# A change to a kernel

A Trainium2 kernel in raw Bass for eight cores. Each change is traced through the code before it is run; then its result is given, and at the end why.

## The inputs

From the reference program:

~~~python
D_MODEL = 1024
BATCH = 8
SEQ = 2048
DEPTH = 2
CHUNK = 64
N_MIXERS = 2
N_A = (DEPTH + 1) // 2
N_B = DEPTH // 2
GMLP_BLOCK = 128
D_GATE = 2 * D_MODEL
A_GROUPS = 8
A_GROUP_DIM = D_GATE // A_GROUPS
CONV_WIDTH = 3
D_FF = 4 * D_MODEL
LN_EPS = 1e-5
DEEPNORM_ALPHA = (2.0 * DEPTH) ** 0.25
DEEPNORM_BETA = (8.0 * DEPTH) ** -0.25
kernel_name = "hybrid_sgu_shortconv_deepnorm_trunk"
def setup_inputs(seed: int = 0) -> dict:
    key = jax.random.key(seed)
    ks = jax.random.split(key, 20)
    f32 = jnp.float32
    nrm = lambda k, shape, scale: jax.random.normal(k, shape, f32) * scale
    x = jax.random.normal(ks[0], (BATCH, SEQ, D_MODEL), f32)
    ln_g = 1.0 + nrm(ks[1], (DEPTH, 2, D_MODEL), 0.02)
    ln_b = nrm(ks[2], (DEPTH, 2, D_MODEL), 0.02)
    a_w_in = nrm(ks[3], (N_A, D_MODEL, 2 * D_GATE), D_MODEL ** -0.5)
    a_b_in = nrm(ks[4], (N_A, 2 * D_GATE), 0.02)
    a_v_g = 1.0 + nrm(ks[5], (N_A, D_GATE), 0.02)
    a_v_b = nrm(ks[6], (N_A, D_GATE), 0.02)
    a_w_s = nrm(ks[7], (N_A, A_GROUPS, GMLP_BLOCK, GMLP_BLOCK), GMLP_BLOCK ** -0.5)
    a_b_s = 1.0 + nrm(ks[8], (N_A, A_GROUPS, GMLP_BLOCK), 0.02)
    a_w_out = nrm(ks[9], (N_A, D_GATE, D_MODEL), DEEPNORM_BETA * D_GATE ** -0.5)
    a_b_out = nrm(ks[10], (N_A, D_MODEL), 0.02)
    b_w_in = nrm(ks[11], (N_B, D_MODEL, 3 * D_MODEL), D_MODEL ** -0.5)
    b_conv = nrm(ks[12], (N_B, CONV_WIDTH, D_MODEL), CONV_WIDTH ** -0.5)
    b_w_out = nrm(ks[13], (N_B, D_MODEL, D_MODEL), DEEPNORM_BETA * D_MODEL ** -0.5)
    mlp_w1 = nrm(ks[14], (DEPTH, D_MODEL, D_FF), D_MODEL ** -0.5)
    mlp_w2 = nrm(ks[15], (DEPTH, D_FF, D_MODEL), DEEPNORM_BETA * D_FF ** -0.5)
    return {"x": x, "ln_g": ln_g, "ln_b": ln_b,
            "a_w_in": a_w_in, "a_b_in": a_b_in, "a_v_g": a_v_g, "a_v_b": a_v_b,
            "a_w_s": a_w_s, "a_b_s": a_b_s, "a_w_out": a_w_out, "a_b_out": a_b_out,
            "b_w_in": b_w_in, "b_conv": b_conv, "b_w_out": b_w_out,
            "mlp_w1": mlp_w1, "mlp_w2": mlp_w2}
~~~

## The kernel

This version passes the check below. Parts that the changes do not touch are left out, as marked.

~~~python
from contextlib import ExitStack
import itertools
import numpy as np
import concourse.bass as bass
import concourse.mybir as mybir
from concourse.bass_utils import run_bass_kernel_spmd
F32 = mybir.dt.float32
BF16 = mybir.dt.bfloat16
AF = mybir.ActivationFunctionType
ALU = mybir.AluOpType
D = 1024
SEQ = 2048
NB = 8
TH = 1024
NT = TH // 128
ALPHA = float((2.0 * 2) ** 0.25)
# ... lines 17 to 21 left out
def _tblock(w, r0, nr, c0):
    nk = nr // 128
    return w[r0:r0 + nr, c0:c0 + 512].reshape(nk, 128, 512).transpose(1, 0, 2).reshape(128, nk * 512)
def prepare_weights(inp):
# ... lines 26 to 47 left out
    cols = np.zeros((128, 73), np.float32)
    cols[0::32, 72] = 1.0
    b_in = f(inp["a_b_in"])[0]
    cols[:, 0:16] = b_in[:2048].reshape(16, 128).T
    cols[:, 16:32] = f(inp["a_v_g"])[0].reshape(16, 128).T
    cols[:, 32:48] = f(inp["a_v_b"])[0].reshape(16, 128).T
    conv = f(inp["b_conv"])[0]
    for k in range(3):
        cols[:, 48 + k * 8:48 + (k + 1) * 8] = conv[k].reshape(8, 128).T
# ... lines 57 to 66 left out
    return {"wsm": wsm, "wbig": wbig, "cols": cols, "rows": rows, "wsT": wsT}
SM_BASE = {"a_u": 0, "b_in": 16, "w1_0": 24, "w1_1": 56}
BIG_BASE = {"a_v": 0, "a_out": 2, "w2_0": 4, "w2_1": 8, "b_out": 12, "b_in_c": 13, "b_in_h": 14}
NCOLS = 73
NSM = 7
G0 = 7
SM_SEQ = []
# ... lines 74 to 84 left out
SM_AT = {k[:3]: n for n, k in enumerate(SM_SEQ)}
BIG_AT = {k[:3]: n for n, k in enumerate(BIG_SEQ)}
class Tally:
# ... lines 88 to 91 left out
    def done(self, sem, *steps, by=1):
        v = self.count.get(sem, 0) + by
        self.count[sem] = v
        for k in steps:
            self.value[sem, k] = v
        return by
    def at(self, sem, step):
        return 16 if self.known is None else self.known[sem, step]
def f_jobs(n):
    groups = [list(range(G0))] + [list(range(a, min(a + 2, n))) for a in range(G0, n, 2)]
    return [(gi == 0, tb, k, i) for gi, grp in enumerate(groups) for tb in range(2) for k, i in enumerate(grp)]
def build_nc(known=None):
# ... lines 104 to 107 left out
    cols_d = nc.dram_tensor("cols", [128, NCOLS], F32, kind="ExternalInput")
# ... lines 109 to 119 left out
    done, at = tally.done, tally.at
    es = ExitStack()
    with es:
        def sb(name, shape, dt):
            return es.enter_context(nc.sbuf_tensor(name, shape, dt))
        xres = sb("xres", [128, NT, D], F32)
        xT = sb("xT", [128, 8, TH], BF16)
        H = sb("H", [128, 16, TH], BF16)
# ... lines 128 to 137 left out
        ones_bf = sb("ones_bf", [128, 128], BF16)
        ident = sb("ident", [128, 128], BF16)
        cols = sb("cols_sb", [128, NCOLS], F32)
# ... lines 141 to 145 left out
        part = [sb(f"part{i}", [128, 4], F32) for i in range(2)]
# ... lines 147 to 150 left out
        psum = [es.enter_context(nc.psum_tensor(f"ps{i}", [128, 512], F32)) for i in range(8)]
# ... lines 152 to 154 left out
        def S(name):
            if name not in sems:
                sems[name] = es.enter_context(nc.semaphore("s_" + name))
            return sems[name]
        bank_of = {}
# ... lines 160 to 162 left out
        ALL, VB, GB = tuple(range(8)), tuple(range(6)), (6, 7)
# ... lines 164 to 171 left out
        def xb_free(e, h, s, tt):
# ... lines 173 to 180 left out
            else:
                e.wait_ge(S("full"), at("full", ("T",) + old + (1,)))
# ... lines 183 to 198 left out
        def _(e):
            def bank(job, sem, step, ring=ALL):
                n = bank_n.get(ring, 0)
                bank_n[ring] = n + 1
                b = ring[n % len(ring)]
                if bank_emptied[b] is not None:
                    e.wait_ge(S(bank_emptied[b][0]), at(*bank_emptied[b]))
                bank_emptied[b] = (sem, step)
                bank_of[job] = b
                return psum[b]
            def transpose(h, s, tt, ring=ALL):
                xs = xb_slot(h, s, tt)
                if s == 0:
                    e.wait_ge(S("xb_cast"), at("xb_cast", tt))
                else:
                    e.wait_ge(S("xb_act"), at("xb_act", (h, s, tt)))
                for q in range(2):
                    ps = bank(("T", h, s, tt, q), "xT", (h, s, tt, q), ring)
                    for c in range(4):
                        ins = e.matmul(ps[:, c * 128:(c + 1) * 128],
                                       xb[xs][:, (4 * q + c) * 128:(4 * q + c + 1) * 128],
                                       ident[:], start=True, stop=True)
                    ins.then_inc(S("full"), done("full", ("T", h, s, tt, q)))
            def gemm_f(ps, w, tb, *steps):
# ... lines 223 to 228 stand in the diff
                    e.wait_ge(S("ws%d" % slot), at("ws%d" % slot, n))
                return [wsm[slot][:, kc, :] for kc in range(8)]
            def quarter_ready(key, q):
                n = BIG_AT[key]
                e.wait_ge(S("wb%d_%d" % (n % 4, q)), at("wb%d_%d" % (n % 4, q), n))
            def x_ready(h, s, tb):
                if (h, s) == (1, 0):
                    e.wait_ge(S("trx%d" % tb), at("trx%d" % tb, 3))
                    return
                mine = range(4 * tb, 4 * tb + 4)
                by_pe = [tt for tt in mine if not by_dma(h, s, tt)]
                if by_pe:
                    e.wait_ge(S("xT"), at("xT", (h, s, by_pe[-1], 1)))
                for tt in mine:
                    if by_dma(h, s, tt):
                        sem, step = moved_by_dma(h, s, tt)
                        e.wait_ge(S(sem), at(sem, step))
            def gate(h, p, g):
                if g == 0:
                    e.wait_ge(S("vn"), at("vn", (h, 2 * p + 1)))
                ps = bank(("g", h, p, g), "gate", (h, p, 2 * g + 1), GB)
                for j in range(2):
                    c = 2 * g + j
                    for i in range(2):
                        ins = e.matmul(ps[:, (2 * j + i) * 128:(2 * j + i + 1) * 128],
                                       vn(2 * p + i)[:, c * 128:(c + 1) * 128], wsT[:, g, :], start=True, stop=True)
                ins.then_inc(S("full"), done("full", ("g", h, p, g)))
            def open_with_bias(banks, rows):
                for i, ps in enumerate(banks):
# ... lines 258 to 275 stand in the diff
                    if (tt, cb) not in v_bank:
                        for c in range(4):
                            v_bank[tt, c] = bank(("v", h, tt, c), "v", (h, tt, c), VB if (h or tt > 1) else ALL)
                        open_with_bias([v_bank[tt, c] for c in range(4)], bhl[0])
                    key = ("av", h, cb // 2)
                    slot, e0 = BIG_AT[key] % 4, (cb % 2) * 8
                    ps = v_bank[tt, cb]
                    for kc in range(8):
                        if tt == 0 and kc % 4 == 0:
                            quarter_ready(key, (e0 + kc) // 4)
                        ins = e.matmul(ps[:], xT[:, kc, tt * 128:(tt + 1) * 128], wbig[slot][:, e0 + kc, :],
                                       start=False, stop=(kc == 7))
                    ins.then_inc(S("full"), done("full", ("v", h, tt, cb), ("big", BIG_AT[key], tt, cb % 2)))
                    if h == 0 and (tt, cb) == (2, 0):
                        e.wait_ge(S("wsT_clean"), at("wsT_clean", 0))
                        for j in range(2):
                            ps = bank(("b2", j), "bias2", j, GB)
                            for g in range(4):
                                ins = e.matmul(ps[:, g * 128:(g + 1) * 128], ones_bf[:], wsT[:, 4 * j + g, :],
                                               start=True, stop=True)
                            ins.then_inc(S("full"), done("full", ("b2", j)))
                    for p, g in gates_v(tt, cb):
                        gate(h, p, g)
                o_bank = {}
                for tt in range(NT):
                    if tt % 2 == 0:
                        for t, cb in itertools.product((tt, tt + 1), range(2)):
                            o_bank[t, cb] = bank(("ao", h, t, cb), "acc", ("ao", h, t, cb), VB)
                        open_with_bias([o_bank[t, cb] for t in (tt, tt + 1) for cb in range(2)], bhl[1])
                    for cb in range(2):
                        key = ("ao", h, cb)
                        slot = BIG_AT[key] % 4
                        ps = o_bank[tt, cb]
                        for kc in range(16):
                            if tt == 0 and kc % 4 == 0:
                                quarter_ready(key, kc // 4)
                            if cb == 0 and tt % 2 == 0 and kc % 4 == 0:
                                e.wait_ge(S("gated"), at("gated", (h, tt // 2, kc // 2 + 1)))
                            ins = e.matmul(ps[:], H[:, kc, tt * 128:(tt + 1) * 128], wbig[slot][:, kc, :],
                                           start=False, stop=(kc == 15))
                        ins.then_inc(S("full"), done("full", ("ao", h, tt, cb), ("big", BIG_AT[key], tt)))
                        for p, g in gates_o(tt, cb):
                            gate(h, p, g)
            def expand(h, l, g, tb):
                nm1 = "w1b" if l else "w1"
                sn = SM_AT[nm1, h, g]
                w = small(sn, tb == 0)
                ps = bank((nm1, h, g, tb), "relu", (nm1, h, g, tb))
                gemm_f(ps, w, tb, (nm1, h, g, tb), ("sm", sn, tb))
            def last_tile(nm2):
                for q, (c0, n) in enumerate(LAST):
                    slot, o = BIG_AT[nm2, 1, 2 + c0 // 512] % 4, c0 % 512
                    ps = bank((nm2, 1, 1, 7, q), "acc", (nm2, 1, 1, 7, q))
                    for kc in range(16):
                        ins = e.matmul(ps[:, 0:n], H[:, kc, 896:1024], wbig[slot][:, kc, o:o + n],
                                       start=(kc == 0), stop=(kc == 15))
                    ins.then_inc(S("full"), done("full", (nm2, 1, 1, 7, q)))
            def mlp(h, l):
                s = 1 if l == 0 else 3
                nm1, nm2 = ("w1", "w2") if l == 0 else ("w1b", "w2b")
                for fh in range(2):
                    for first, tb, k, i in f_jobs(16):
                        if l == 1 and fh == 0 and first and tb == 0:
                            continue
                        if first and k == 0:
                            x_ready(h, s, tb)
                        expand(h, l, fh * 16 + i, tb)
                        if fh == 0 and first and tb == 0 and k in (1, 4):
                            transpose(h, s, 6 if k == 1 else 7)
                    for tt in range(NT):
# ... lines 346 to 348 left out
                        for cb in range(2):
                            key = (nm2, h, 2 * fh + cb)
                            slot = BIG_AT[key] % 4
                            ps = bank((nm2, h, fh, tt, cb), "acc", (nm2, h, fh, tt, cb))
                            for kc in range(16):
                                if tt == 0 and kc % 4 == 0:
                                    quarter_ready(key, kc // 4)
                                if cb == 0 and tt in (0, 4):
                                    if kc == 0 and fh == 0 and tt == 0:
                                        e.wait_ge(S("sq_act"), at("sq_act", (nm1, h, G0 - 1, 0)))
                                    if kc == 0 and (tt == 4 or fh == 1):
                                        e.wait_ge(S("sq"), at("sq", (nm1, h, fh * 16 + 7, tt // 4)))
                                    if kc == 7 and tt == 0 and fh == 0:
                                        e.wait_ge(S("sq"), at("sq", (nm1, h, 7, 0)))
                                    if kc >= 8:
                                        e.wait_ge(S("sq"), at("sq", (nm1, h, fh * 16 + kc, tt // 4)))
                                ins = e.matmul(ps[:], H[:, kc, tt * 128:(tt + 1) * 128], wbig[slot][:, kc, :],
                                               start=(kc == 0), stop=(kc == 15))
                            ins.then_inc(S("full"), done("full", (nm2, h, fh, tt, cb), ("big", BIG_AT[key], tt)))
            def layer_b(h):
                kc_, kh_, ko_ = ("bc", h, 0), ("bh", h, 0), ("bo", h, 0)
                def from_big(key, dc, first):
                    slot, e0, c0 = BIG_AT[key] % 4, (dc // 4) * 8, (dc % 4) * 128
                    if first:
                        quarter_ready(key, e0 // 4)
                        quarter_ready(key, e0 // 4 + 1)
                    return [wbig[slot][:, e0 + kc, c0:c0 + 128] for kc in range(8)]
                def out_tile(tt):
                    slot = BIG_AT[ko_] % 4
                    for cb in range(2):
                        ps = bank(("bout", h, tt, cb), "acc", ("bout", h, tt, cb))
                        for kc in range(8):
                            if tt == 0 and kc % 4 == 0:
                                quarter_ready(ko_, cb * 2 + kc // 4)
                            if cb == 0 and tt in (0, 4) and kc % 7 == 0:
                                e.wait_ge(S("conv"), at("conv", (h, 6 + kc // 7, tt // 4)))
                            ins = e.matmul(ps[:], H[:, kc, tt * 128:(tt + 1) * 128], wbig[slot][:, cb * 8 + kc, :],
                                           start=(kc == 0), stop=(kc == 7))
                        ins.then_inc(S("full"), done("full", ("bout", h, tt, cb), ("big", BIG_AT[ko_], tt, cb)))
                for tb in range(2):
                    x_ready(h, 2, tb)
                    for dc in range(8):
                        ps = bank(("bc", h, dc, tb), "c_copy", (h, dc, tb))
                        gemm_f(ps, from_big(kc_, dc, tb == 0 and dc % 4 == 0), tb, ("bc", h, dc, tb),
                               ("big", BIG_AT[kc_], dc, tb))
                        ps = bank(("bh", h, dc, tb), "ch", (h, dc, tb))
                        gemm_f(ps, from_big(kh_, dc, tb == 0 and dc % 4 == 0), tb, ("bh", h, dc, tb),
                               ("big", BIG_AT[kh_], dc, tb))
                        sn = SM_AT["b", h, tb * 8 + dc]
                        ps = bank(("bb", h, dc, tb), "conv", (h, dc, tb))
                        gemm_f(ps, small(sn, True), tb, ("bb", h, dc, tb), ("sm", sn, 1))
                        if tb == 1 and dc % 2 == 1:
                            out_tile(dc // 2)
                for tt in range(4, NT):
                    out_tile(tt)
                x_ready(h, 3, 0)
                for i in range(G0):
# ... lines 406 to 414 stand in the diff
                layer_b(h)
                mlp(h, 1)
        @block.scalar
        def _(e):
            t1_free = [None] * 3
            def move_xT(h, s, tt):
                for q in range(2):
                    job = ("T", h, s, tt, q)
                    e.wait_ge(S("full"), at("full", job))
                    e.activation(out=xT[:, 4 * q:4 * q + 4, tt * 128:(tt + 1) * 128],
                                 in_=psum[bank_of[job]][:].rearrange("p (c t) -> p c t", c=4), func=AF.Copy).then_inc(
                        S("xT"), done("xT", (h, s, tt, q)))
            def root(name, h, tt):
                e.wait_ge(S("aggr"), at("aggr", (name, h, tt)))
                e.activation(out=rs[tt % 2][:], in_=mv[tt % 2][:, 1:2], func=AF.Sqrt, bias=EPS).then_inc(
                    S("root"), done("root", (name, h, tt)))
            def cast(h, s, tt, sem, step):
                xs = xb_slot(h, s, tt)
                xb_free(e, h, s, tt)
                e.wait_ge(S(sem), at(sem, step))
                e.activation(out=xb[xs][:], in_=xres[:, tt, :], func=AF.Copy).then_inc(
                    S("xb_act"), done("xb_act", (h, s, tt)))
            def spread(name, h, tt, in_, s, xs, n):
                e.wait_ge(S("mean"), at("mean", (name, h, tt)))
                ins = e.activation(out=xs, in_=in_, func=AF.Square, bias=nmean[tt % 2][:], accum_out=sqs[tt % 2][:])
                ins.then_inc(S("spread"), done("spread", (name, h, tt)))
            def spread_tile(name, h, s, tt):
                xb_free(e, h, s, tt)
                spread(name, h, tt, xres[:, tt, :], s, xb[xb_slot(h, s, tt)][:], D)
                e.wait_ge(S("spread"), at("spread", (name, h, tt)))
# ... lines 445 to 458 stand in the diff
                    if cb == 0 and tt >= 2:
                        e.wait_ge(S("vn"), at("vn", (h, tt - 2)))
                    if cb == 0 and tt == 1 and h == 0:
                        e.wait_ge(S("xb_cast"), at("xb_cast", 7))
                    if cb == 0 and tt == 1 and h == 1:
                        e.wait_ge(S("normed"), at("normed", ("w2b", 0, 7)))
                    e.activation(out=vraw[tt % 2][:, cb * 512:(cb + 1) * 512], in_=psum[bank_of[job]][:],
                                 func=AF.Gelu, accum_out=sums[tt % 2][:, cb:cb + 1]).then_inc(S("v"), done("v", (h, tt, cb)))
                    if cb == 3:
                        if tt == 0 and h == 1:
                            e.wait_ge(S("out1"), at("out1", (0, 7)))
                        if tt >= 6:
                            e.wait_ge(S("full"), at("full", ("g", h, 0, 7)))
                        spread("v", h, tt, vraw[tt % 2], 0, vn(tt), 2048)
                for tt in range(NT):
                    if tt >= 1:
                        cast(h, 1, tt - 1, "normed", ("ao", h, tt - 1))
                    if tt < 7:
                        spread_tile("ao", h, 1, tt)
                    else:
                        root("ao", h, tt)
            def relu(h, l, g, tb, reader):
                job = ("w1b" if l else "w1", h, g, tb)
                ts = len(t1_use) % 3
                t1_use[job] = ts
                e.wait_ge(S("full"), at("full", job))
                if t1_free[ts] is not None:
                    e.wait_ge(S(t1_free[ts][0]), at(*t1_free[ts]))
                e.activation(out=t1[ts][:], in_=psum[bank_of[job]][:], func=AF.Relu).then_inc(
                    S("relu"), done("relu", job))
                t1_free[ts] = (reader, job)
            def square(h, l, i):
                job = ("w1b" if l else "w1", h, i, 0)
                e.wait_ge(S("relu"), at("relu", job))
                e.activation(out=H[:, i, 0:512], in_=t1[t1_use[job]][:], func=AF.Square).then_inc(
                    S("sq_act"), done("sq_act", job))
            def mlp(h, l):
                s = 1 if l == 0 else 3
                nm1, nm2 = ("w1", "w2") if l == 0 else ("w1b", "w2b")
                for fh in range(2):
                    for first, tb, k, i in f_jobs(16):
                        if fh == 0 and first and tb == 0:
                            if l == 1:
                                continue
                            relu(h, l, i, tb, "sq_act")
                            square(h, l, i)
                            if k == 1:
                                move_xT(h, s, 6)
                            if k == 2:
                                cast(h, 1, 7, "normed", ("ao", h, 7))
                            if k == 4:
                                move_xT(h, s, 7)
# ... lines 511 to 518 left out
            def layer_b(h):
                def conv_in(dc, tb):
                    cs = dc % 2
                    e.wait_ge(S("full"), at("full", ("bc", h, dc, tb)))
                    if dc >= 2 or tb == 1:
                        e.wait_ge(S("ch"), at("ch", (h, dc - 2, tb) if dc >= 2 else (h, 6 + dc, 0)))
                    e.activation(out=scrB[0][:, cs * 512:(cs + 1) * 512], in_=psum[bank_of["bc", h, dc, tb]][:],
                                 func=AF.Copy).then_inc(S("c_copy"), done("c_copy", (h, dc, tb)))
                def conv_tap(dc, tb):
# ... lines 528 to 531 left out
                    e.activation(out=scrB[1][:, cs * 512:(cs + 1) * 512], in_=scrA[:, lo:lo + 512], func=AF.Identity,
                                 scale=cols[:, 64 + dc:65 + dc]).then_inc(S("tap"), done("tap", (h, dc, tb)))
# ... lines 534 to 536 left out
                    cast(h, 3, tt, "normed", ("bout", h, tt))
                def expand(i):
                    relu(h, 1, i, 0, "sq_act")
                    square(h, 1, i)
                for tb in range(2):
                    for dc in range(8):
                        conv_in(dc, tb)
                        conv_tap(dc, tb)
                        if tb == 0 and dc == 0:
                            cast(h, 2, 7, "normed", ("w2", h, 7))
                        if tb == 1 and dc % 2 == 1:
                            if dc >= 3:
                                cast_out(dc // 2 - 1)
                            spread_out(dc // 2)
                for tt in range(4, NT):
                    spread_out(tt)
                    cast_out(tt - 1)
                    if tt == 6:
                        expand(0)
                expand(1)
                expand(2)
                move_xT(h, 3, 6)
                expand(3)
                cast_out(7)
                expand(4)
# ... lines 562 to 568 stand in the diff
            for h in range(2):
                layer_a(h)
                mlp(h, 0)
                layer_b(h)
                mlp(h, 1)
        @block.vector
        def _(e):
            def statistics(name, h, tt, src, n, sem, steps):
                s = tt % 2
                for q in range(n):
                    e.wait_ge(S(sem), at(sem, steps[q]))
                    ins = e.bn_stats(st[s][:, q, :], src[:, q * 512:(q + 1) * 512])
                    ins.then_inc(S("stat"), done("stat", (name, h, tt, q)))
                e.wait_ge(S("stat"), at("stat", (name, h, tt, n - 1)))
                e.bn_aggr(mv[s][:], st[s][:, 0:n, :]).then_inc(S("aggr"), done("aggr", (name, h, tt)))
            def inverse(name, h, tt):
                s = tt % 2
                e.wait_ge(S("root"), at("root", (name, h, tt)))
                e.reciprocal(rs[s][:], rs[s][:]).then_inc(S("inv"), done("inv", (name, h, tt)))
            def mean(name, h, tt, n, width):
                s = tt % 2
                sem, step = ("v", (h, tt, 3)) if name == "v" else ("acc", (name, h, tt, 1))
                e.wait_ge(S(sem), at(sem, step))
                e.tensor_scalar(out=part[s][:, 0:n], in0=sums[s][:, 0:n], scalar1=-1.0 / width, scalar2=None,
                                op0=ALU.mult, op1=ALU.add, accum_out=nmean[s][:]).then_inc(
                    S("mean"), done("mean", (name, h, tt)))
            def accumulate(name, step, h, tt, cb, first, summed=False):
                job = step
                e.wait_ge(S("full"), at("full", job))
                z = xres[:, tt, cb * 512:(cb + 1) * 512]
                if summed:
                    ins = e.scalar_tensor_tensor(out=z, in0=z, scalar=ALPHA, in1=psum[bank_of[job]][:],
                                                 op0=ALU.mult, op1=ALU.add, accum_out=sums[tt % 2][:, cb:cb + 1])
                elif first:
                    ins = e.scalar_tensor_tensor(out=z, in0=z, scalar=ALPHA, in1=psum[bank_of[job]][:],
                                                 op0=ALU.mult, op1=ALU.add)
                else:
                    ins = e.tensor_tensor(z, z, psum[bank_of[job]][:], op=ALU.add)
                ins.then_inc(S("acc"), done("acc", job))
# ... lines 608 to 627 left out
            def last_tile(name):
                z, s = xres[:, 7, :], 1
                for q, (c0, n) in enumerate(LAST):
                    job = (name, 1, 1, 7, q)
                    e.wait_ge(S("full"), at("full", job))
                    e.tensor_tensor(z[:, c0:c0 + n], z[:, c0:c0 + n], psum[bank_of[job]][:, 0:n],
                                    op=ALU.add).then_inc(S("acc"), done("acc", job))
                    e.wait_ge(S("acc"), at("acc", job))
                    e.bn_stats(st[s][:, q, :], z[:, c0:c0 + n]).then_inc(S("stat"), done("stat", (name, 1, 7, q)))
                e.wait_ge(S("stat"), at("stat", (name, 1, 7, 2)))
                e.bn_aggr(mv[s][:], st[s][:, 0:3, :]).then_inc(S("aggr"), done("aggr", (name, 1, 7)))
                e.wait_ge(S("aggr"), at("aggr", (name, 1, 7)))
                e.wait_ge(S("out1"), at("out1", (1, 5)))
                for c0 in (0, 512):
                    zc = z[:, c0:c0 + 512]
                    e.scalar_tensor_tensor(out=zc, in0=zc, scalar=mv[s][:, 0:1], in1=lnc[:, 0, c0:c0 + 512],
                                           op0=ALU.subtract, op1=ALU.mult).then_inc(
                        S("centred"), done("centred", (name, 1, 7, c0)))
                    if c0 == 0:
                        inverse(name, 1, 7)
                        e.wait_ge(S("inv"), at("inv", (name, 1, 7)))
                    e.wait_ge(S("centred"), at("centred", (name, 1, 7, c0)))
                    e.scalar_tensor_tensor(out=scrB[1][:, c0:c0 + 512], in0=zc, scalar=rs[s][:],
                                           in1=lnc[:, 1, c0:c0 + 512], op0=ALU.mult, op1=ALU.add).then_inc(
                        S("normed"), done("normed", (name, 1, 7, c0)))
            def lnc_ready(idx, h):
# ... lines 654 to 662 stand in the diff
            def cast_x(tt):
                xs = xb_slot(0, 0, tt)
                e.wait_ge(S("x%d" % tt), at("x%d" % tt, (0, 0)))
                if tt >= 3:
                    e.wait_ge(S("full"), at("full", ("T", 0, 0, tt - 3, 1)))
                e.tensor_copy(xb[xs][:], xres[:, tt, :]).then_inc(S("xb_cast"), done("xb_cast", tt))
            def bias_rows(j):
                src = scrA[:, j * 512:(j + 1) * 512]
                low = scrB[1][:, 0:512]
                high = scrB[0].bitcast(BF16)[:, 0:512]
                for i in range(4):
                    e.wait_ge(S("row%d_%d" % (j, i)), 16)
                e.tensor_copy(high, src).then_inc(S("hl"), done("hl", (j, 0)))
                e.wait_ge(S("hl"), at("hl", (j, 0)))
                e.tensor_copy(low, high).then_inc(S("hl"), done("hl", (j, 1)))
                e.wait_ge(S("hl"), at("hl", (j, 1)))
                e.tensor_tensor(src, src, low, op=ALU.subtract).then_inc(S("hl"), done("hl", (j, 2)))
                e.wait_ge(S("hl"), at("hl", (j, 2)))
                e.tensor_tensor(low, low, src, op=ALU.subtract).then_inc(S("hl"), done("hl", (j, 3)))
                e.wait_ge(S("hl"), at("hl", (j, 3)))
                e.scalar_tensor_tensor(out=bhl[j][:], in0=low, scalar=cols[:, 72:73], in1=src, op0=ALU.mult,
                                       op1=ALU.add).then_inc(S("bhl"), done("bhl", j))
                e.wait_ge(S("bhl"), at("bhl", j))
            def spatial_bias():
                e.wait_ge(S("s_row"), at("s_row", 0))
                for g in range(8):
                    if g % 4 == 0:
                        e.wait_ge(S("full"), at("full", ("b2", g // 4)))
                    for j in range(2):
                        c = 2 * g + j
                        ins = e.scalar_tensor_tensor(
                            out=bias2[:, c, :], in0=psum[bank_of["b2", g // 4]][:, (g % 4) * 128:(g % 4 + 1) * 128],
                            scalar=cols[:, 32 + c:33 + c], in1=lnc[:, 1, g * 128:(g + 1) * 128],
                            op0=ALU.mult, op1=ALU.add)
                    if g % 4 == 3:
                        ins.then_inc(S("bias2"), done("bias2", g // 4))
# ... lines 699 to 710 left out
            def gate(h, p, g):
                ts = gate_n[0] % 3
                gate_n[0] += 1
                job = ("g", h, p, g)
                e.wait_ge(S("full"), at("full", job))
# ... lines 716 to 720 left out
                for j in range(2):
# ... lines 722 to 724 left out
                    e.scalar_tensor_tensor(out=t1[ts][:, sl].rearrange("p (i t) -> p i t", i=2),
                                           in0=psum[bank_of[job]][:, sl].rearrange("p (i t) -> p i t", i=2),
                                           scalar=cols[:, 16 + c:17 + c], in1=b2, op0=ALU.mult,
# ... lines 728 to 733 left out
            def layer_a(h):
                if h == 0:
                    for tt in range(4, NT):
                        cast_x(tt)
                    e.wait_ge(S("cols"), 16)
# ... lines 739 to 745 left out
                for tt, cb in v_jobs(h):
                    if h == 0 and (tt, cb) in ((0, 2), (1, 2)):
                        continue
# ... lines 749 to 780 left out
            def mlp(h, l):
                nm1, nm2 = ("w1", "w2") if l == 0 else ("w1b", "w2b")
                for fh in range(2):
                    for first, tb, k, i in f_jobs(16):
                        g = fh * 16 + i
                        if fh == 0 and first and tb == 0:
                            continue
                        job = (nm1, h, g, tb)
                        hidden = t1[t1_use[job]][:]
                        e.wait_ge(S("relu"), at("relu", job))
                        e.tensor_tensor(H[:, i, tb * 512:(tb + 1) * 512], hidden, hidden,
                                        op=ALU.mult).then_inc(S("sq"), done("sq", job))
# ... lines 793 to 808 left out
            def layer_b(h):
                def conv(dc, tb):
# ... lines 811 to 817 left out
                    e.wait_ge(S("full"), at("full", ("bh", h, dc, tb)))
                    e.wait_ge(S("c_copy"), at("c_copy", (h, dc, tb)))
                    e.tensor_tensor(scrA[:, lo:lo + 512], psum[bank_of["bh", h, dc, tb]][:],
# ... lines 821 to 828 left out
                    e.scalar_tensor_tensor(out=y, in0=scrA[:, lo - 1:lo + 511], scalar=cols[:, 56 + dc:57 + dc], in1=y,
# ... lines 830 to 832 left out
                    e.scalar_tensor_tensor(out=y, in0=scrA[:, lo - 2:lo + 510], scalar=cols[:, 48 + dc:49 + dc], in1=y,
                                           op0=ALU.mult, op1=ALU.add).then_inc(S("tap0"), done("tap0", (h, dc, tb)))
                    e.wait_ge(S("tap0"), at("tap0", (h, dc, tb)))
                    e.wait_ge(S("full"), at("full", ("bb", h, dc, tb)))
                    e.tensor_tensor(H[:, dc, tb * 512:(tb + 1) * 512], psum[bank_of["bb", h, dc, tb]][:], y,
# ... lines 838 to 866 left out
        def _(e):
            def load_small(n):
                slot = n % NSM
                if n >= NSM:
                    e.wait_ge(S("full"), at("full", ("sm", n - NSM, 1)))
# ... lines 872 to 876 left out
            def load_big(n, quarters):
                slot = n % 4
                for q in quarters:
                    if n >= 4:
                        e.wait_ge(S("full"), at("full", last_use(n - 4)))
                    sem = "wb%d_%d" % (slot, q)
                    e.dma_start(out=wbig[slot][:, 4 * q:4 * q + 4, :].rearrange("p a b -> p (a b)"),
                                in_=wbig_ap[BIG_SEQ[n][3]][:, q * 2048:(q + 1) * 2048]).then_inc(
                        S(sem), done(sem, n, by=16))
            def behind(h, s, tt):
                sem, step = moved_by_dma(h, s, tt)
                e.wait_ge(S(sem), at(sem, step))
            def load_smalls(name, h, i0, i1):
                for i in range(i0, i1):
                    load_small(SM_AT[name, h, i])
            gate_n = [0]
            def gate(h, p, g):
                ts = gate_n[0] % 3
                gate_n[0] += 1
                hs = H[:, 2 * g:2 * g + 2, p * 256:(p + 1) * 256]
                e.wait_ge(S("gate"), at("gate", (h, p, 2 * g + 1)))
                e.tensor_tensor(hs, t1[ts][:].rearrange("p (j t) -> p j t", j=2), hs, op=ALU.mult).then_inc(
                    S("gated"), done("gated", (h, p, g)))
            def power(h, tt):
                s = tt % 2
                e.wait_ge(S("var"), at("var", (h, tt)))
                e.tensor_tensor(rs[s][:], var[s][:], mhalf[:], op=ALU.pow).then_inc(
# ... lines 904 to 909 stand in the diff
                    for i in plan:
                        if i == "q":
                            load_big(BIG_AT["av", 0, q // 4], [q % 4])
                            q += 1
                        else:
                            load_small(SM_AT["u", 0, i])
                    while q < 8:
                        load_big(BIG_AT["av", 0, q // 4], [q % 4])
                        q += 1
                    e.dma_start(out=wsT[:].rearrange("p a b -> p (a b)"), in_=wsT_d.ap()).then_inc(S("wsT"), 16)
                else:
                    load_smalls("u", h, 7, 16)
                load_big(BIG_AT["ao", h, 0], range(4))
                e.wait_ge(S("mhalf"), at("mhalf", 0))
                for tt, cb in v_jobs(h):
                    if cb == 0 and (tt >= 2 or (h and tt == 1)):
                        before = [0, 1] if (h == 0 and tt == 2) else [tt - 1]
                        for p, g in gates_v(tt, 0):
                            gate(h, p, g)
                        for t in before:
                            power(h, t)
                    elif cb:
                        for p, g in gates_v(tt, cb):
                            gate(h, p, g)
# ... lines 934 to 987 left out
        def _(e):
            def load_x(h, part, tt):
                r0 = (h * NT + tt) * 128
                e.dma_start(out=xres[:, tt, :], in_=x_ap[r0:r0 + 128, :]).then_inc(
                    S("x%d" % tt), done("x%d" % tt, (h, part), by=16))
            def transpose(h, s, tt):
                sem, step = moved_by_dma(h, s, tt)
                e.wait_ge(S("xb_act"), at("xb_act", (h, s, tt)))
                reader = {1: ("v", h, 7, 3), 2: ("w1", h, 31, 1), 3: ("bb", h, 7, tt // 4)}[s]
                e.wait_ge(S("full"), at("full", reader))
                e.dma_start_transpose(out=xT[:, :, tt * 128:(tt + 1) * 128], in_=xb[xb_slot(h, s, tt)][:]).then_inc(
                    S(sem), done(sem, step, by=16))
            def transpose_tokens(tt):
                if tt == 0:
                    e.wait_ge(S("xh"), at("xh", 7))
                    e.wait_ge(S("full"), at("full", ("w1b", 0, 31, 1)))
                sem = "trx%d" % (tt // 4)
                e.dma_start_transpose(out=xT[:, :, tt * 128:(tt + 1) * 128],
# ... lines 1006 to 1011 left out
            def layer_a(h):
# ... lines 1013 to 1017 left out
                e.wait_ge(S("full"), at("full", ("g", h, 1, 7)))
# ... lines 1019 to 1023 left out
                e.wait_ge(S("full"), at("full", ("g", h, 2, 7)))
# ... lines 1025 to 1028 left out
            def mlp(h, l):
# ... lines 1030 to 1034 left out
                        transpose(h, 2, tt)
                    e.wait_ge(S("normed"), at("normed", ("w2", h, 7)))
                    load_ln(2, h)
                    for tt in range(6):
                        transpose(h, 3, tt)
                else:
                    e.wait_ge(S("normed"), at("normed", ("bout", h, 7)))
                    load_ln(3, h)
                    if h == 0:
                        for tt in range(NT):
                            transpose_tokens(tt)
                    for tt in range(NT):
                        o = tt % 2
                        r0 = (h * NT + tt) * 128
                        if (h, tt) == (1, 7):
                            for c0 in (0, 512):
                                e.wait_ge(S("normed"), at("normed", ("w2b", 1, 7, c0)))
                                e.dma_start(out=out_ap[r0:r0 + 128, c0:c0 + 512],
                                            in_=scrB[1][:, c0:c0 + 512]).then_inc(
                                    S("last%d" % (c0 // 512)), 16)
                            break
                        e.wait_ge(S("normed"), at("normed", ("w2b", h, tt)))
                        e.dma_start(out=out_ap[r0:r0 + 128, :], in_=scrB[o][:]).then_inc(
                            S("out%d" % o), done("out%d" % o, (h, tt), by=16))
                        if h == 0 and tt < 2:
# ... lines 1060 to 1065 stand in the diff
                for i in range(4):
                    r0 = 9 * 1024 + i * 512 if j == 0 else 8 * 1024 + (i % 2) * 512
                    e.dma_start(out=scrA[32 * i:32 * i + 2, j * 512:(j + 1) * 512],
                                in_=row_bc(r0, 512, parts=2)).then_inc(S("row%d_%d" % (j, i)), 16)
            e.dma_start(out=lnc[:, 1, :], in_=row_bc(11 * 1024, 1024)).then_inc(S("s_row"), done("s_row", 0, by=16))
            for h in range(2):
                layer_a(h)
                mlp(h, 0)
                mlp(h, 1)
            e.wait_ge(S("out0"), at("out0", (1, 6)))
            e.wait_ge(S("out1"), at("out1", (1, 5)))
            e.wait_ge(S("last0"), 16)
            e.wait_ge(S("last1"), 16)
    return nc if known is not None else tally.value
_NC_CACHE = {}
def _get_nc(layers):
    if layers not in _NC_CACHE:
        _NC_CACHE[layers] = build_nc(build_nc())
    return _NC_CACHE[layers]
def _run(layers, x, wts):
    nc = _get_nc(layers)
    in_maps = []
    for b in range(NB):
        m = {"x": np.ascontiguousarray(x[b])}
        m.update(wts)
# ... lines 1091 to 1103 left out
~~~

## The check

Each version is built for the chip and then run in the instruction-level simulator with its race detector on. The run must end, and the outputs must be finite and agree with the reference within bounds. A version can fail by a data race, a semaphore race, a deadlock, NaN or inf, wrong values, a read of memory that it has not written, or a refusal by the build. The simulator fills memory that was never written with NaN and refuses most reads of bytes that still belong to an earlier tile. The race detector takes semaphore waits and drains, with what follows from them, as order. Queue order serves between TensorE's matmuls and transposes, except in the row-tile case below; on another engine it does not order a compute instruction's write after an earlier compute instruction's read, whatever the distance. It also counts as data races, when nothing orders them, two engines on one PSUM bank and 32-partition quadrant, reads included; two matmuls from different row tiles of one tiling mode into one bank and quadrant; and two Pool instructions in which different Q7 cores both read or both write the same 16 partitions, the cores being counted from each operand's start partition. A wait on an engine's compute instruction covers its earlier compute instructions. Most reads of SBUF or PSUM bytes last written under another tensor's name are refused, padding included.

## Change 1, to the kernel above

~~~diff
--- before.py
+++ after.py
@@ -223,6 +223,30 @@
                 for kc in range(8):
                     ins = e.matmul(ps[:], w[kc], xT[:, kc, tb * 512:(tb + 1) * 512], start=(kc == 0), stop=(kc == 7))
                 ins.then_inc(S("full"), done("full", *steps))
+            def idle_products(n):
+                for _ in range(n):
+                    e.matmul(psum[7][:, 0:128], ones_bf[:], ones_bf[:], start=True, stop=True)
+            def first_blocks():
+                def part(i, a, c0, n, *steps):
+                    ps = bank(("u", 0, i, a), "u", (0, i, a))
+                    w = small(SM_AT["u", 0, i], a == 0)
+                    for kc in range(8):
+                        ins = e.matmul(ps[:, 0:n], w[kc], xT[:, kc, c0:c0 + n], start=(kc == 0), stop=(kc == 7))
+                    ins.then_inc(S("full"), done("full", ("u", 0, i, a), *steps))
+                for i in range(G0):
+                    if i == 0:
+                        e.wait_ge(S("xT"), at("xT", (0, 0, 3, 1)))
+                    part(i, 0, 0, 512)
+                    if i == 0:
+                        e.wait_ge(S("xT"), at("xT", (0, 0, 5, 1)))
+                    if i == 6:
+                        transpose(0, 0, 7)
+                    part(i, "a", 512, 256)
+                    if i == 5:
+                        transpose(0, 0, 6)
+                e.wait_ge(S("xT"), at("xT", (0, 0, 7, 1)))
+                for i in range(G0):
+                    part(i, "b", 768, 256, ("sm", SM_AT["u", 0, i], 1))
             def small(n, first):
                 slot = n % NSM
                 if first:
@@ -258,18 +282,18 @@
                     e.matmul(ps[:], ones_bf[32 * i:32 * i + 32, :], rows[32 * i:32 * i + 32, :], start=True, stop=False,
                              tile_position=(32 * i, 0))
             def layer_a(h):
+                if h == 0:
+                    first_blocks()
                 for first, tb, k, i in f_jobs(16):
+                    if first and h == 0:
+                        continue
                     if first and k == 0:
                         x_ready(h, 0, tb)
                     sn = SM_AT["u", h, i]
                     w = small(sn, tb == 0)
                     ps = bank(("u", h, i, tb), "u", (h, i, tb))
                     gemm_f(ps, w, tb, ("u", h, i, tb), ("sm", sn, tb))
-                    if first and tb == 0:
-                        if h == 0 and 3 <= k <= 6:
-                            transpose(0, 0, k + 1)
                 if h == 0:
-                    e.wait_ge(S("ones"), at("ones", 0))
                     e.wait_ge(S("bhl"), at("bhl", 1))
                 v_bank = {}
                 for tt, cb in v_jobs(h):
@@ -406,9 +430,12 @@
                     expand(h, 1, i, 0)
                     if i in (3, 5):
                         transpose(h, 3, 6 + i // 5)
+            e.wait_ge(S("ones"), at("ones", 0))
+            idle_products(40)
             e.wait_ge(S("ident"), at("ident", 0))
-            for tt in range(4):
+            for tt in range(6):
                 transpose(0, 0, tt)
+                idle_products(10)
             for h in range(2):
                 layer_a(h)
                 mlp(h, 0)
@@ -445,14 +472,28 @@
                 e.activation(out=rs[tt % 2][:], in_=sqs[tt % 2][:], func=AF.Sqrt, scale=1.0 / D, bias=EPS).then_inc(
                     S("root"), done("root", (name, h, tt)))
             def layer_a(h):
+                def gelu_part(i, a, c0, n):
+                    job = ("u", 0, i, a)
+                    e.wait_ge(S("full"), at("full", job))
+                    e.activation(out=H[:, i, c0:c0 + n], in_=psum[bank_of[job]][:, 0:n], func=AF.Gelu,
+                                 bias=cols[:, i:i + 1]).then_inc(S("u"), done("u", (0, i, a)))
+                if h == 0:
+                    for i in range(G0):
+                        gelu_part(i, 0, 0, 512)
+                        if i == 6:
+                            move_xT(0, 0, 7)
+                        gelu_part(i, "a", 512, 256)
+                        if i == 5:
+                            move_xT(0, 0, 6)
+                    for i in range(G0):
+                        gelu_part(i, "b", 768, 256)
                 for first, tb, k, i in f_jobs(16):
+                    if first and h == 0:
+                        continue
                     job = ("u", h, i, tb)
                     e.wait_ge(S("full"), at("full", job))
                     e.activation(out=H[:, i, tb * 512:(tb + 1) * 512], in_=psum[bank_of[job]][:], func=AF.Gelu,
                                  bias=cols[:, i:i + 1]).then_inc(S("u"), done("u", (h, i, tb)))
-                    if first and tb == 0:
-                        if h == 0 and 3 <= k <= 6:
-                            move_xT(0, 0, k + 1)
                 for tt, cb in v_jobs(h):
                     job = ("v", h, tt, cb)
                     e.wait_ge(S("full"), at("full", job))
@@ -562,7 +603,7 @@
                 expand(5)
                 move_xT(h, 3, 7)
                 expand(6)
-            for tt in range(4):
+            for tt in range(6):
                 if tt == 0:
                     e.wait_ge(S("cols"), 16)
                 move_xT(0, 0, tt)
@@ -654,9 +695,9 @@
                 e.wait_ge(S("lncg"), at("lncg", (h, idx)))
                 e.wait_ge(S("lncb"), at("lncb", (h, idx)))
             def load_and_identity():
+                e.memset(ones_bf[:], 1.0).then_inc(S("ones"), done("ones", 0))
                 e.memset(t1[0][:, 0:128], 1.0).then_inc(S("one"), done("one", 0))
                 e.memset(scrA[:, 0:1024], 0.0).then_inc(S("zeroed"), done("zeroed", 0))
-                e.memset(ones_bf[:], 1.0).then_inc(S("ones"), done("ones", 0))
                 e.memset(mhalf[:], -0.5).then_inc(S("mhalf"), done("mhalf", 0))
                 e.wait_ge(S("diag"), at("diag", 0))
                 e.tensor_copy(ident[:], t1[0][:, 0:128]).then_inc(S("ident"), done("ident", 0))
@@ -904,6 +945,7 @@
                     S("power"), done("power", (h, tt)))
             def layer_a(h):
                 if h == 0:
+                    e.wait_ge(S("x3"), at("x3", (0, 0)))
                     load_smalls("u", 0, 0, 7)
                     plan = [7, "q", 8, 9, "q", 10, "q", 11, 12, "q", 13, "q", 14, 15]
                     q = 0
@@ -1060,6 +1102,8 @@
                             load_x(1, 0, tt)
             e.dma_start(out=cols[:], in_=cols_d.ap()).then_inc(S("cols"), 16)
             for tt in range(NT):
+                if tt == 6:
+                    e.wait_ge(S("ws4"), at("ws4", 4))
                 load_x(0, 0, tt)
             e.wait_ge(S("zeroed"), at("zeroed", 0))
             for j in range(2):
~~~

### Trace

1. Hunks in diff order.
 - PE helpers: `idle_products(n)` writes `psum[7][:, 0:128]` from `ones_bf`. `first_blocks()` splits the first seven u blocks into columns 0–511, 512–767 and 768–1023.
 - PE `layer_a`: for h == 0 the first group goes through `first_blocks`; the `ones` wait leaves.
 - PE prologue: the `ones` wait comes first, then 40 idle products, then six transposes instead of four, each followed by 10 idle products.
 - ScalarE `layer_a`: `gelu_part` in the same split, with moves of tiles 6 and 7.
 - ScalarE prologue: six moves instead of four.
 - VectorE: the `ones_bf` memset moves to the front.
 - Pool: a wait on `x3` before the small loads.
 - SP: a wait on `ws4` before `x6`.

2. New name and operand legality. `ones_bf` is [128, 128] BF16 in SBUF. As both stationary and moving operand, it gives a [128, 128] fp32 output in bank 7, which is legal. The first reader is now `idle_products(40)`, preceded by `e.wait_ge(S("ones"), at("ones", 0))`. The memset increments that semaphore, so the bytes are written before the read.
 The later bias matmuls and `b2` products are on the same queue after that wait, so the `ones` wait dropped from `layer_a` loses nothing.

3. VectorE memset order. `ones_bf`, `t1[0]`, `scrA` and `mhalf` are distinct buffers, and each memset keeps its own semaphore. Reordering them leaves every dependency with its own wait.

4. Could the load waits form a cycle? SP issues x0..x5 and then waits for `ws4`. Pool waits for `x3`, already issued by SP, then loads smalls 0..6, where `n >= NSM` is false for each, so no PE progress is needed. `ws4` reaches 16 from n = 4. Its next increment, at n = 11, needs PE to have used block 4, and the threshold remains 16. There is no cycle.

5. Are the casts available for transposes 4 and 5 in the prologue? `cast_x(4)` heads VectorE's `layer_a` and waits for `("T", 0, 0, 1, 1)`, which PE issues before T4. `cast_x(5)` waits for T2. PE's T4 waits for `xb_cast` 4. Every edge points back to earlier PE work, so this does not hang. Where `cast_x(0..3)` is called is left out.

6. PE and ScalarE order inside the first group.
 - First trip, PE: `part(0, 0, 0, 512)`, then a wait for xT of tile 5, then `part(0, "a", 512, 256)`. ScalarE moved tiles 0..5 in its prologue, so those waits can be met.
 - Trips 5 and 6, PE: (5,0), (5,a), T6, (6,0), T7, (6,a). ScalarE: (5,0), (5,a), move 6, (6,0), move 7, (6,a). The sequences agree.
 - Then PE waits for `xT` of (7,1) before the seven "b" parts, covering columns 768–1023, which are tiles 6 and 7.
 Each part takes its bank with the emptier `("u", (0, i, a))`, and `gelu_part` increments exactly those keys. `small` waits at a == 0 and reuses the slot later; the last use signs `("sm", ..., 1)`, which `load_small` waits for. Whether left-out VectorE lines name `("u", (0, i, 1))` for i < 7 cannot be seen.

7. Who owns bank 7 while the idle products run? They call neither `bank()` nor any wait:
 `e.matmul(psum[7][:, 0:128], ones_bf[:], ones_bf[:], start=True, stop=True)`.
 The allocator is `n = bank_n.get(ring, 0)` and `b = ring[n % len(ring)]`, with `ALL = tuple(range(8))`. These transposes are the first PE users of that ring:
 - T0: banks 0, 1; T1: banks 2, 3; T2: banks 4, 5; T3: banks 6, 7.
 - T4: n = 8, 9, banks 0, 1; T5: n = 10, 11, banks 2, 3.

8. The first 40 products and those after T0, T1 and T2 precede any reader of bank 7. On PE, the T3 q = 1 write comes after them in program order, and matmuls complete in program order, so those writes are harmless.

9. After T3 the picture differs. T3 q = 1 fills `psum[7][:, 0:512]` with four blocks and its last matmul increments `full`. PE then issues ten products into `psum[7][:, 0:128]` straight away. ScalarE, in `move_xT(0, 0, 3)` with q = 1, waits only for `full` at `("T", 0, 0, 3, 1)` and then reads `psum[bank_of[job]][:]`, the whole of bank 7, into xT chunks 4..7.
 Is there a PE wait for `xT` at (0, 0, 3, 1) before those ten products? The code between is only `transpose(0, 0, tt)` followed by `idle_products(10)`; the waits inside `transpose` concern `xb_cast` and the banks' previous emptiers. For T3 those banks had none. None covers the move.

10. Could a later wait order the remaining idle writes? T4 waits for xT (0,0,0,0) and (0,0,0,1); T5 waits for (0,0,1,0) and (0,0,1,1). None reaches (0,0,3,1). The products after T4 and T5 are therefore unordered with that read too. The first PE wait that covers it is `e.wait_ge(S("xT"), at("xT", (0, 0, 3, 1)))` in `first_blocks`, after all the idle products.

11. Consequence. The Trainium skill's PSUM page says that a TensorE write and a ScalarE access to one bank and quadrant at once raise a collision, with no arbitration. Here the bytes also overlap: columns 0–127 hold the transposed chunk 4 of tile 3, and the product replaces them with 128.0. If the write lands first, xT is wrong; but the unordered pair exists on every schedule, so the race detector meets it whatever the timing.

12. Weighing. Start-up loads, operand legality and the split u blocks show no fault in the printed lines. The write of bank 7 after T3 against the ScalarE read of the same bank is unordered with certainty. Wrong values could follow, but the race in the prologue precedes any output comparison. The forecast is a data race on PSUM bank 7.

Verdict before the run: it fails with a data race (chance of passing: 3 in 100).

### Result

The version failed with a data race.

~~~text
PsumBankConflict: PSUM bank conflict (core 0): Activation READ(ps7) and the earlier PE WRITE(ps7) both use PSUM bank 7, partitions 0-31, and nothing orders them: the earlier instruction is PE instruction #112 and engine Activation is only synchronized with PE instructions through #102.
Prior Instruction I-163 :  PE Matmult out=[dt.float32@ps7_set:[[512, 128], [1, 128]]] in=[dt.bfloat16@ones_bf_set:[[128, 128], [1, 128]], dt.bfloat16@ones_bf_set:[[128, 128], [1, 128]]] start_tensor_calc=True stop_tensor_calc=True tile_size=(128, 128) tile_position=(0, 0) 
Current Instruction I-8755 : ACT Activation out=[dt.bfloat16@xT_set+4480:[[8192, 128], [1024, 4], [1, 128]]] in=[dt.float32@ps7_set:[[512, 128], [1, 512]], 0, 1, 0] func=ActivationFunctionType.Copy  update:S[s_xT]++1
  Fil
~~~

## Trying a fix

Step 9 found this fault: PE instruction #112 is the last of the ten idle products after T3, #102 is the matmul signalling T3's q = 1, and the Activation READ(ps7) is its move. The products need a bank whose previous reader PE has awaited.

~~~diff
--- before.py
+++ after.py
@@ -225,6 +225,9 @@
                 ins.then_inc(S("full"), done("full", *steps))
             def idle_products(n):
+                b = ALL[bank_n.get(ALL, 0) % len(ALL)]
+                if bank_emptied[b] is not None:
+                    e.wait_ge(S(bank_emptied[b][0]), at(*bank_emptied[b]))
                 for _ in range(n):
-                    e.matmul(psum[7][:, 0:128], ones_bf[:], ones_bf[:], start=True, stop=True)
+                    e.matmul(psum[b][:, 0:128], ones_bf[:], ones_bf[:], start=True, stop=True)
             def first_blocks():
                 def part(i, a, c0, n, *steps):
~~~

The products now go to the bank that the next `bank()` call takes: 0, 2, 4, 6, then 0, 2, 4 after T3, T4 and T5. The last three wait for the q = 0 moves of tiles 0, 1 and 2, whose `full` PE has already issued, so no cycle arises. The next real job overwrites the bank in PE order. What remains is a second fault in left-out lines, hidden by this early race; the printed order of the split blocks shows none. Chance of passing: 88 in 100.

The patched version passed the check.

The run confirms that the race is gone and no second fault shows in the check; the patched version was not run on a chip. The patch cures the fault and keeps every product. PE now waits, before the products after T3, T4 and T5, until the bank's last move has ended; the next bank job, T4, T5 or `part(0, 0, 0, 512)`, needs that move anyway. The `ws4`, `x3` and split-block hunks passed only together.

## Why change 1 failed

The deciding rule comes from the check and the Trainium skill's PSUM page: two engines on one bank and quadrant need an ordering, and `full` orders the read after the transpose but gives none for later PE writes.

Before the change every printed PSUM write of the prologue belonged to a job that took its bank through `bank()`, which waits for the previous emptier.

A chip could be harmed (not run): the skill says such accesses, when they fall at the same time, raise `PSUM_COLLISION` and mostly return wrong data to the reader.

The trace in hindsight. The forecast was right, and by the right cause. Steps 7, 9 and 10 decided it, and they hold.

Step 5 left the calls of `cast_x(0..3)` open, and step 6 left open whether unprinted VectorE lines name `("u", (0, i, 1))`. The patched version keeps all of that code, so those doubts, and the `ws4` and `x3` waits of step 4, are settled for the check.

To carry over. When filler matmuls write a fixed PSUM bank outside the bank allocator, run the allocator's ring through the jobs interleaved with them. Wherever filler follows a job on that bank, check that a PE wait between them covers the other engine's read of it, since the `full` wait does not hold back later PE writes.
